# Start-up phase reworked: gain broadcast through the PE, earlier x and weight loads, GpSimd share of the weight split, warm-up matmuls spread out

A Trainium2 kernel in Tile, reviewed for correctness before it was run.

## The reference

~~~python
import jax, jax.numpy as jnp
from jax import lax
import numpy as np
D_MODEL = 1024
BATCH = 1
SEQ = 1024
DEPTH = 1
D_A = D_MODEL
G_A = 8
GROUP_A = D_A // G_A
CHUNK_A = 128
H_B = 8
DK_B = D_MODEL // H_B
DV_B = D_MODEL // H_B
D_B = H_B * DK_B
CHUNK_B = 64
D_FF = 4 * D_MODEL
IN_WIDTHS = (D_A, D_A, D_B, D_B, D_B, D_B, D_MODEL, D_MODEL)
N_IN = 2 * D_A + 4 * D_B + 2 * D_MODEL
EPS = 1e-6
kernel_name = 'hybrid_sgu_hgrn2_block'
def rms_norm(x, g):
    xf = x.astype(jnp.float32)
    y = xf * lax.rsqrt(jnp.mean(xf * xf, axis=-1, keepdims=True) + EPS)
    return (y * g.astype(jnp.float32)).astype(x.dtype)
def layer_norm(x, g, b):
    xf = x.astype(jnp.float32)
    mu = jnp.mean(xf, axis=-1, keepdims=True)
    xc = xf - mu
    y = xc * lax.rsqrt(jnp.mean(xc * xc, axis=-1, keepdims=True) + EPS)
    return (y * g.astype(jnp.float32) + b.astype(jnp.float32)).astype(x.dtype)
def spatial_gating(u, v, ln_g, ln_b, w_s, b_s):
    B, S, _ = v.shape
    v = layer_norm(v, ln_g, ln_b)
    v = v.reshape(B, S // CHUNK_A, CHUNK_A, G_A, GROUP_A)
    causal = jnp.tril(jnp.ones((CHUNK_A, CHUNK_A), dtype=bool))
    w = jnp.where(causal[None], w_s, jnp.zeros_like(w_s))
    mixed = jnp.einsum('gts,bnsgc->bntgc', w, v) + jnp.transpose(b_s)[None, None, :, :, None]
    return u * mixed.reshape(B, S, D_A)
def hgrn2_chunk_step(state, inputs):
    qc, lfc, kc, vc = inputs
    bcum = jnp.cumsum(lfc, axis=-2)
    causal = jnp.tril(jnp.ones((CHUNK_B, CHUNK_B), dtype=bool))[:, :, None]
    diff = bcum[..., :, None, :] - bcum[..., None, :, :]
    decay = jnp.where(causal, jnp.exp(jnp.where(causal, diff, 0.0)), 0.0)
    scores = jnp.einsum('bhtk,bhsk,bhtsk->bhts', qc, kc, decay)
    o_intra = jnp.einsum('bhts,bhsv->bhtv', scores, vc)
    o_inter = jnp.einsum('bhtk,bhkv->bhtv', qc * jnp.exp(bcum), state)
    b_last = bcum[..., -1:, :]
    new_state = (jnp.exp(b_last[..., 0, :])[..., None] * state
                 + jnp.einsum('bhsk,bhsv->bhkv', kc * jnp.exp(b_last - bcum), vc))
    return new_state, o_intra + o_inter
def hgrn2_mix(q_raw, f_raw, i_raw, g_raw, lb, norm_g):
    B, S, _ = q_raw.shape
    nc = S // CHUNK_B
    q = jax.nn.silu(q_raw.astype(jnp.float32))
    lbf = lb.astype(jnp.float32)
    log_f = jnp.logaddexp(jnp.log(lbf), jnp.log1p(-lbf) + jax.nn.log_sigmoid(f_raw.astype(jnp.float32)))
    k = -jnp.expm1(log_f)
    v = i_raw.astype(jnp.float32)
    def to_chunks(t, dh):
        return t.reshape(B, nc, CHUNK_B, H_B, dh).transpose(1, 0, 3, 2, 4)
    xs = (to_chunks(q, DK_B), to_chunks(log_f, DK_B), to_chunks(k, DK_B), to_chunks(v, DV_B))
    s0 = jnp.zeros((B, H_B, DK_B, DV_B), jnp.float32)
    _, o = lax.scan(hgrn2_chunk_step, s0, xs)
    o = o.transpose(1, 0, 3, 2, 4).reshape(B, S, H_B, DV_B)
    gate = jax.nn.silu(g_raw.astype(jnp.float32)).reshape(B, S, H_B, DV_B)
    o = rms_norm(o, norm_g) * gate
    return o.reshape(B, S, D_B).astype(q_raw.dtype)
def setup_inputs(seed: int = 0) -> dict:
    key = jax.random.key(seed)
    ks = jax.random.split(key, 20)
    f32 = jnp.float32
    def nrm(k, shape, scale):
        return jax.random.normal(k, shape, f32) * scale
    return {
        'x': jax.random.normal(ks[0], (BATCH, SEQ, D_MODEL), f32),
        'mix_norm_g': 1.0 + nrm(ks[1], (DEPTH, D_MODEL), 0.02),
        'w_in': nrm(ks[2], (DEPTH, D_MODEL, N_IN), D_MODEL ** -0.5),
        'sgu_norm_g': 1.0 + nrm(ks[3], (DEPTH, D_A), 0.02),
        'sgu_norm_b': nrm(ks[4], (DEPTH, D_A), 0.02),
        'w_spatial': nrm(ks[5], (DEPTH, G_A, CHUNK_A, CHUNK_A), CHUNK_A ** -0.5),
        'b_spatial': 1.0 + nrm(ks[6], (DEPTH, G_A, CHUNK_A), 0.02),
        'lower_bounds': nrm(ks[7], (DEPTH, D_B), 0.1),
        'hgrn_norm_g': 1.0 + nrm(ks[8], (DEPTH, DV_B), 0.02),
        'w_branch_a': nrm(ks[9], (DEPTH, D_A, D_MODEL), D_A ** -0.5),
        'w_branch_b': nrm(ks[10], (DEPTH, D_B, D_MODEL), D_B ** -0.5),
        'w_out': nrm(ks[11], (DEPTH, D_MODEL, D_MODEL), D_MODEL ** -0.5),
        'mlp_norm_g': 1.0 + nrm(ks[12], (DEPTH, D_MODEL), 0.02),
        'w_mlp_up': nrm(ks[13], (DEPTH, D_MODEL, D_FF), D_MODEL ** -0.5),
        'w_mlp_down': nrm(ks[14], (DEPTH, D_FF, D_MODEL), D_FF ** -0.5),
        'final_norm_g': 1.0 + nrm(ks[15], (D_MODEL,), 0.02),
    }
def reference(x, mix_norm_g, w_in, sgu_norm_g, sgu_norm_b, w_spatial, b_spatial, lower_bounds,
              hgrn_norm_g, w_branch_a, w_branch_b, w_out, mlp_norm_g, w_mlp_up, w_mlp_down,
              final_norm_g):
    lb_all = jnp.cumsum(jax.nn.softmax(lower_bounds.astype(jnp.float32), axis=0), axis=0)
    lb_all = lb_all - lb_all[0:1]
    for l in range(DEPTH):
        h = rms_norm(x, mix_norm_g[l])
        z = h @ w_in[l]
        parts = []
        start = 0
        for w in IN_WIDTHS:
            parts.append(z[..., start:start + w])
            start += w
        u, v, q_raw, f_raw, i_raw, g_raw, gate_a, gate_b = parts
        a = spatial_gating(jax.nn.gelu(u), jax.nn.gelu(v), sgu_norm_g[l], sgu_norm_b[l],
                           w_spatial[l], b_spatial[l])
        b = hgrn2_mix(q_raw, f_raw, i_raw, g_raw, lb_all[l], hgrn_norm_g[l])
        merged = (jax.nn.sigmoid(gate_a) * (a @ w_branch_a[l])
                  + jax.nn.sigmoid(gate_b) * (b @ w_branch_b[l]))
        x = x + merged @ w_out[l]
        h = rms_norm(x, mlp_norm_g[l])
        x = x + jnp.square(jax.nn.relu(h @ w_mlp_up[l])) @ w_mlp_down[l]
    return rms_norm(x, final_norm_g)
_first_inputs = setup_inputs
def setup_inputs(seed=0):
    import zlib
    import numpy as np
    out = dict(_first_inputs(seed))
    spreads = {}
    factors = {'mix_norm_g': 3.727,
     'sgu_norm_g': 52.606,
     'sgu_norm_b': 52.483,
     'b_spatial': 33.43,
     'hgrn_norm_g': 32.751,
     'mlp_norm_g': 15.075,
     'final_norm_g': 8.12}
    for name, (base, spread) in spreads.items():
        noise = np.random.default_rng([zlib.crc32(name.encode()), seed]).standard_normal(out[name].shape)
        drawn = base * np.exp(spread * noise) if base else spread * noise
        out[name] = __import__('jax').numpy.asarray(drawn.astype(out[name].dtype))
    for name, factor in factors.items():
        out[name] = (out[name] * factor).astype(out[name].dtype)
    return out
_narrow_inputs = setup_inputs
def setup_inputs(seed=0):
    out = dict(_narrow_inputs(seed))
    wider = {'sgu_norm_g': 4.99,
     'sgu_norm_b': 4.97,
     'b_spatial': 4.81,
     'hgrn_norm_g': 4.79,
     'final_norm_g': 3.18}
    for name, times in wider.items():
        mean = out[name].mean()
        out[name] = (mean + times * (out[name] - mean)).astype(out[name].dtype)
    return out
_drawn_inputs = setup_inputs
def setup_inputs(seed=0):
    import zlib
    import numpy as np
    out = dict(_drawn_inputs(seed))
    spreads = {}
    factors = {}
    for name, (base, spread) in spreads.items():
        noise = np.random.default_rng([zlib.crc32(name.encode()), seed]).standard_normal(out[name].shape)
        drawn = base * np.exp(spread * noise) if base else spread * noise
        out[name] = __import__('jax').numpy.asarray(drawn.astype(out[name].dtype))
    for name, factor in factors.items():
        out[name] = (out[name] * factor).astype(out[name].dtype)
    return out
~~~

## The kernel before

This version passed the check below.

Parts that the change does not touch are left out, as marked.

~~~python
import math
from contextlib import ExitStack, nullcontext
import numpy as np
import concourse.bass as bass
import concourse.tile as tile
from concourse import mybir
from concourse.masks import make_identity
from concourse._compat import with_exitstack
F32 = mybir.dt.float32
F32R = mybir.dt.float32r
U8 = mybir.dt.uint8
AF = mybir.ActivationFunctionType
ALU = mybir.AluOpType
PSUM = bass.MemoryType.PSUM
P = 128
T = 1024
D = 1024
NT = T // P
KD = D // P
NH = 8
NG = 8
FF = 4 * D
EPS = 1e-6
HALF = 512
TPH = HALF // P
LEVELS = (64, 32, 16, 8, 4, 2)
N_PLAIN = 1
HID = ("11", "12", "22", "S1", "S2", "S3", "S4")
DOWN = ((0,), (2, 4), (6, 8), (10, 12))
N_WARM = 20
GROUPS = ((64, 32, 16, 8), (1, 4, 2))
SUM_AT = 5
COL_U, COL_V, COL_Q, COL_F, COL_I, COL_G, COL_GA, COL_GB = [i * 1024 for i in range(8)]
@with_exitstack
def kernel_body(
    ctx: ExitStack,
    tc: tile.TileContext,
    x,
    mix_norm_g,
    w_in,
    sgu_norm_g,
    sgu_norm_b,
    w_spatial,
    b_spatial,
    lower_bounds,
    hgrn_norm_g,
    w_branch_a,
    w_branch_b,
    w_out,
    mlp_norm_g,
    w_mlp_up,
    w_mlp_down,
    final_norm_g,
    reset_row,
    level_masks,
    diag_mask,
    odd_mask,
    swap_mask,
    out,
):
    nc = tc.nc
    x2d = x[0]
    out2d = out[0]
    depth = lower_bounds.shape[0]
    dram = ctx.enter_context(tc.tile_pool(name="dram", bufs=1, space=bass.MemoryType.DRAM))
    def scratch(name):
        return dram.tile([D, T], F32, name=f"{name}_dram")
    def rows(t, j, half):
        return t[j * P:(j + 1) * P, half * HALF:(half + 1) * HALF]
    b_dram, m_dram, ga_dram, gb_dram, q_dram, g_dram = (
        scratch(n) for n in ("b", "m", "ga", "gb", "q", "g"))
    a_dram = dram.tile([2, 2, P, 2, 4, HALF], F32R, name="a_dram")
    v_dram = dram.tile([T, D], F32, name="v_dram")
    x1_dram = dram.tile([T, D], F32, name="x1_dram")
    op_dram = dram.tile([len(HID), FF // 256 - 2, P, HALF], F32, name="op_dram")
    hid_dram = dram.tile([HALF, T], F32, name="hid_dram")
    h21_dram = dram.tile([P, 2, 4, HALF], F32R, name="h21_dram")
    const = ctx.enter_context(tc.tile_pool(name="const", bufs=1))
    w4p = ctx.enter_context(tc.tile_pool(name="w4p", bufs=8))
    actp = ctx.enter_context(tc.tile_pool(name="actp", bufs=4))
    pad = ctx.enter_context(tc.tile_pool(name="pad", bufs=1, side="right"))
    pad.tile([P, 8], F32, name="pad")
    wpool = ctx.enter_context(tc.tile_pool(name="wpool", bufs=8, side="right"))
    stp = ctx.enter_context(tc.tile_pool(name="stp", bufs=8, side="right"))
    small = ctx.enter_context(tc.tile_pool(name="small", bufs=3, side="right"))
    pg = ctx.enter_context(tc.tile_pool(name="pg", bufs=4, space=PSUM))
    ps = ctx.enter_context(tc.tile_pool(name="ps", bufs=3, space=PSUM))
    pm = ctx.enter_context(tc.tile_pool(name="pm", bufs=1, space=PSUM))
    V = nc.vector
    ident = const.tile([P, P], F32, name="ident")
    make_identity(nc, ident)
    def mm(o, a, b, start, stop, skip=False):
        nc.tensor.matmul(o, lhsT=a, rhs=b, start=start, stop=stop, skip_group_check=skip)
    def act_copy(dst, src):
        return nc.scalar.activation(dst, src, AF.Copy)
    def sub(dst, a, b):
        V.tensor_tensor(out=dst, in0=a, in1=b, op=ALU.subtract)
    def add(dst, a, b):
        return V.tensor_tensor(out=dst, in0=a, in1=b, op=ALU.add)
    def mul(dst, a, b):
        V.tensor_tensor(out=dst, in0=a, in1=b, op=ALU.mult)
    def split(hi, lo, src):
        act_copy(hi, src)
        sub(lo, src, hi.bitcast(F32))
    def exp_table(after=None):
        with tc.high_priority():
            if after is None:
                nc.scalar.preload_act_table_set("natural_log_exp_and_others")
            else:
                with tc.issue_after(after.ins):
                    nc.scalar.preload_act_table_set("natural_log_exp_and_others")
    exp_table()
    def stage(shape=(P, HALF)):
        return stp.tile(list(shape), F32, name="st", tag="st")
    def stage2(shape=(P, HALF)):
        return wpool.tile(list(shape), F32, name="st2", tag="wt", bufs=3)
    def pbank():
        return pg.tile([P, HALF], F32, name="o", tag="g")
    def pbank2(shape=(P, HALF)):
        return ps.tile(list(shape), F32, name="o2", tag="s")
    def load_g(src, pool):
        t = pool.tile([P, D], F32, name="g_bc", bufs=1)
        nc.gpsimd.dma_start(t, src.partition_broadcast(P))
        return t
    def load_raw(src, n1, n2):
        raw = wpool.tile([P, n1, n2], F32, name="wraw", tag="wraw", bufs=2)
        nc.sync.dma_start(raw, src)
        return raw
    def wsplit(src, pool=None, bufs=None):
        n1, n2 = src.shape[1:]
        hi, lo = ((pool or w4p).tile([P, n1, n2], F32R, name=n, tag="w4", bufs=bufs) for n in ("whi", "wlo"))
        split(hi, lo, src)
        return hi, lo
    def cols(w2d, c0, n):
        return w2d[:, c0:c0 + n].rearrange("(k p) c -> p k c", p=P)
    def weights_T(w2d, c0):
        raw = load_raw(cols(w2d, c0, 256), KD, 256)
        return [wsplit(raw[:, :, c * P:(c + 1) * P]) for c in range(2)]
    def weights_N512(w2d, c0):
        ws = []
        for kb in range(2):
            raw = load_raw(w2d[kb * 512:(kb + 1) * 512, c0:c0 + HALF].rearrange("(k p) c -> p k c", p=P), 4, HALF)
            ws += [wsplit(raw[:, 2 * i:2 * i + 2, :]) for i in range(2)]
        return ws
    def gemm_T(o, w, act, half):
        hi, lo = w
        for k in range(KD):
            q = act[k // 4][half]
            kk = k % 4
            mm(o, hi[:, k, :], q[:, 0, kk, :], k == 0, False)
            mm(o, hi[:, k, :], q[:, 1, kk, :], False, False)
            mm(o, lo[:, k, :], q[:, 0, kk, :], False, k == KD - 1)
    def gemm_N(o, ws, kper, act, t):
        half, tt = t // TPH, (t % TPH) * P
        for k in range(KD):
            q = act[k // 4][half]
            kk = k % 4
            hi, lo = ws[k // kper]
            ki = k % kper
            a_hi = q[:, 0, kk, tt:tt + P]
            a_lo = q[:, 1, kk, tt:tt + P]
            mm(o, a_hi, hi[:, ki, :], k == 0, False)
            mm(o, a_hi, lo[:, ki, :], False, False)
            mm(o, a_lo, hi[:, ki, :], False, k == KD - 1)
    def operands(w2d, c0):
        raw = load_raw(cols(w2d, c0, 256), KD, 256)
        b11, b12 = raw[:, 0:4, 0:P], raw[:, 0:4, P:256]
        b21, b22 = raw[:, 4:8, 0:P], raw[:, 4:8, P:256]
        def tmp():
            return wpool.tile([P, 4, P], F32, name="wt", tag="wt", bufs=3)
        def op(src):
            o = w4p.tile([P, 2, 4, P], F32R, name="wop", tag="w4")
            split(o[:, 0], o[:, 1], src)
            return o
        w11 = op(b11)
        t1, t2 = tmp(), tmp()
        sub(t1, b12, b11)
        sub(t2, b22, t1)
        w2 = op(t2)
        w1 = op(t1)
        yield w11, w2, w1
        t3 = tmp()
        sub(t3, b22, b12)
        w3 = op(t3)
        w21 = op(b21)
        t4 = tmp()
        sub(t4, b21, t2)
        yield w3, w21, op(t4), op(b22)
    def prod(o, w, a, first):
        for k in range(4):
            mm(o, w[:, 0, k, :], a[:, 0, k, :], first and k == 0, False, not first)
            mm(o, w[:, 0, k, :], a[:, 1, k, :], False, False, not first)
            mm(o, w[:, 1, k, :], a[:, 0, k, :], False, k == 3, not first)
    summed = None
    def winograds(sets, A):
        nonlocal summed
        sets = list(sets)
        gen = operands(*sets[0][:2])
        first = next(gen)
        for i, (_, _, out_cb, *mid) in enumerate(sets):
            w11, w2, w1 = first
            w3, w21, w4, w22 = next(gen)
            pa, pb, pd = pbank(), pbank(), pbank2()
            prod(pa, w11, A["11"], True)
            s1 = stage()
            act_copy(s1, pa)
            prod(pb, w2, A["S2"], True)
            u2 = stage()
            summed = add(u2, pb, s1)
            prod(pd, w1, A["S1"], True)
            for f in mid:
                f()
            prod(pb, w3, A["S3"], False)
            u3 = stage()
            add(u3, pb, s1)
            if i + 1 < len(sets):
                gen = operands(*sets[i + 1][:2])
                first = next(gen)
            prod(pa, w21, A["12"], False)
            out_cb(0, 0, pa, None)
            add(u3, pd, u3)
            out_cb(1, 1, u3, u3)
# ... lines 223 to 228 left out
    def quarter():
        return actp.tile([P, 2, 4, HALF], F32R, name="aq", tag="aq")
    def part(A, n, sel, shape, eng):
        f = stage(shape)
        eng.tensor_tensor(out=f, in0=sel(A[n], 0).bitcast(F32), in1=sel(A[n], 1).bitcast(F32), op=ALU.add)
        return f
    def put(A, n, sel, f):
        split(sel(A[n], 0), sel(A[n], 1), f)
    def sums(A, sel, shape):
        f21 = part(A, "21", sel, shape, V)
        s2 = part(A, "22", sel, shape, V)
        add(s2, f21, s2)
        put(A, "S1", sel, s2)
        f11 = part(A, "11", sel, shape, nc.gpsimd)
        sub(s2, s2, f11)
        put(A, "S2", sel, s2)
        sub(f11, f11, f21)
        put(A, "S3", sel, f11)
    def sum4(A, sel, shape):
        s2 = part(A, "S2", sel, shape, V)
        f12 = part(A, "12", sel, shape, nc.gpsimd)
        sub(f12, f12, s2)
        put(A, "S4", sel, f12)
    def sum_rows(A, t, kept):
        tt = (t % TPH) * P
        shape = (P, 4, P)
        def sel(q, i):
            return q[:, i, :, tt:tt + P]
        f1, p2 = kept
        if t >= TPH:
            add(f1, p2, f1)
            put(A, "S1", sel, f1)
        else:
            s2 = part(A, "S1", sel, shape, nc.gpsimd)
            sub(s2, s2, f1)
            put(A, "S2", sel, s2)
            sub(s2, p2, s2)
            put(A, "S4", sel, s2)
            f21 = part(A, "21", sel, shape, nc.gpsimd)
            sub(f1, f1, f21)
            put(A, "S3", sel, f1)
    def rsqrt_eps(ms, n):
        v = small.tile([P, n], F32, name="rv", tag=f"rv{n}")
        V.tensor_scalar(v, ms, EPS, None, ALU.add)
        y = small.tile([P, n], F32, name="ry", tag=f"ry{n}")
        nc.scalar.activation(y, v, AF.Ln)
        nc.scalar.activation(y, y, AF.Exp, scale=-0.5)
        w = small.tile([P, n], F32, name="rw", tag=f"rw{n}")
        mul(w, y, y)
        mul(w, w, v)
        V.tensor_scalar(w, w, -0.5, 1.5, ALU.mult, ALU.add)
        mul(y, y, w)
        return y
    def rms_scale(xs, tmp):
        ms = small.tile([P, 2], F32, name="ms")
        for c in range(2):
            nc.scalar.activation(tmp, xs[c], AF.Square, scale=1.0 / math.sqrt(D), accum_out=ms[:, c:c + 1])
        me, v, y, w = (small.tile([P, 1], F32, name=n) for n in ("me", "rv1", "ry1", "rw1"))
        V.tensor_scalar(me, ms[:, 0:1], EPS, None, ALU.add)
        nc.scalar.activation(y, ms[:, 1:2], AF.Ln, bias=me)
        nc.scalar.activation(y, y, AF.Exp, scale=-0.5)
        add(v, ms[:, 1:2], me)
        V.scalar_tensor_tensor(w, y, v, y, ALU.mult, ALU.mult)
        V.tensor_scalar(w, w, -0.5, 1.5, ALU.mult, ALU.add)
        return y, w
    def rms_norm(xs, g_bc, outs):
        y, w = rms_scale(xs, outs[1])
        rs = small.tile([P, 1], F32, name="rs")
        mul(rs, y, w)
        for c in range(2):
            V.scalar_tensor_tensor(outs[c], xs[c], rs, g_bc[:, c * HALF:(c + 1) * HALF], ALU.mult, ALU.mult)
    def norm_transpose(xs, g_bc, quarters, t, keep=False):
        h = [xs[0], stage()]
        rms_norm(xs, g_bc, h)
        half, tt = t // TPH, (t % TPH) * P
        for kq in range(2):
            pt = pbank2((P, 4, P))
            for j in range(4):
                nc.tensor.transpose(pt[:, j, :], h[kq][:, j * P:(j + 1) * P], ident)
            q = quarters[kq][half]
            split(q[:, 0, :, tt:tt + P], q[:, 1, :, tt:tt + P], pt)
            if keep and kq == 0:
                f1 = stage2((P, 4, P))
                act_copy(f1, pt)
        if keep:
            return f1, pt
    def load_split(dst, src, half):
        raw = load_raw(src[:, half * HALF:(half + 1) * HALF].rearrange("(k p) t -> p k t", p=P), 4, HALF)
        for k in range(0, 4, 2):
            split(dst[:, 0, k:k + 2], dst[:, 1, k:k + 2], raw[:, k:k + 2])
    idle = pbank()
    ones = stage((P, P))
    V.memset(ones, 1.0)
    for i in range(N_WARM):
        mm(idle[:, 0:P], ones, ones, True, True)
    w2 = w_in[0]
    with tc.tile_pool(name="sp", bufs=1) as sp:
        A = {n: quarter() for n in ("21", "11", "12", "22")}
        for n in ("S1", "S2", "S3"):
            A[n] = sp.tile([P, 2, 4, HALF], F32R, name=f"op{n}")
        hq = [[A["11"], A["21"]], [A["12"], A["22"]]]
        with tc.tile_pool(name="p0", bufs=3) as p0:
            g_bc = load_g(mix_norm_g[0], p0)
            for t in range(NT):
                xt = p0.tile([P, D], F32, name="xt")
                nc.sync.dma_start(xt, x2d[t * P:(t + 1) * P, :])
                if t == 1:
                    ws = weights_N512(w2, COL_V)
                norm_transpose([xt[:, 0:HALF], xt[:, HALF:D]], g_bc, hq, t)
        def column(src, name):
            t = const.tile([P, src.shape[-1] // P], F32, name=name)
            nc.gpsimd.dma_start(t, src.rearrange("(c p) -> p c", p=P), allow_slow_non_contiguous=True)
            return t
        lng = column(sgu_norm_g[0], "lng")
        lnb = column(sgu_norm_b[0], "lnb")
        hng = column(hgrn_norm_g[0], "hng")
        V.tensor_scalar(hng, hng, -0.5, None, ALU.mult)
        eps_c = const.tile([P, 1], F32, name="eps_c")
        V.memset(eps_c, EPS)
        lbx = const.tile([P, depth, NH], F32, name="lbx")
        for l in range(depth):
            nc.gpsimd.dma_start(lbx[:, l, :], lower_bounds[l].rearrange("(c p) -> p c", p=P),
                                allow_slow_non_contiguous=True)
        lbm, lbs, lb0, lb, l1m, oml, laa, l1a, al1 = (
            const.tile([P, NH], F32, name=n)
            for n in ("lbm", "lbs", "lb0", "lb", "l1m", "oml", "laa", "l1a", "al1"))
        V.tensor_copy(lbm, lbx[:, 0, :])
        for l in range(1, depth):
            V.tensor_tensor(out=lbm, in0=lbm, in1=lbx[:, l, :], op=ALU.max)
        for l in range(depth):
            sub(lbx[:, l, :], lbx[:, l, :], lbm)
        nc.scalar.activation(lbx, lbx, AF.Exp)
        V.tensor_copy(lbs, lbx[:, 0, :])
        for l in range(1, depth):
            add(lbs, lbs, lbx[:, l, :])
        V.reciprocal(lbs, lbs)
        mul(lb0, lbx[:, 0, :], lbs)
        sub(lb, lb0, lb0)
        V.tensor_scalar(oml, lb, -1.0, 1.0, ALU.mult, ALU.add)
        nc.scalar.activation(l1m, oml, AF.Ln)
        V.tensor_scalar(laa, lb, 2.0 ** -63, None, ALU.max)
        nc.scalar.activation(laa, laa, AF.Ln)
        V.tensor_scalar(l1a, lb, 0.0, -1e30, ALU.is_le, ALU.mult)
        add(laa, laa, l1a)
        sub(l1a, l1m, laa)
        sub(al1, laa, l1m)
        st6 = const.tile([P, NT, 2, 6], F32, name="st6")
        mv = const.tile([P, NT, 2], F32, name="mv")
        def v_block(c, ws, t):
            o = pbank()
            gemm_N(o, ws, 2, hq, t)
            vt = stage()
            last = nc.scalar.activation(vt, o, AF.Gelu_apprx_tanh)
            V.bn_stats(st6[:, t, c, :], vt)
            if c == 1:
                V.bn_aggr(mv[:, t, :], st6[:, t])
            nc.gpsimd.dma_start(v_dram[t * P:(t + 1) * P, c * HALF:(c + 1) * HALF], vt)
            return last
        def sel(kk):
            return lambda q, i: q[:, i, kk, :]
        for t in range(NT):
            v_block(0, ws, t)
            if t == SUM_AT:
                sums(A, sel(0), (P, HALF))
        vps = ExitStack()
        vp = vps.enter_context(tc.tile_pool(name="vp", bufs=1))
        wT = vp.tile([P, NG, P], F32, name="wT")
        bsb = vp.tile([P, NG, P], F32, name="bsb")
        ones = vp.tile([P, P], F32, name="ones")
        V.memset(ones, 1.0)
        nc.gpsimd.dma_start(wT, w_spatial[0].rearrange("g t s -> t g s"))
        nc.gpsimd.dma_start(bsb, b_spatial[0].partition_broadcast(P))
        nc.gpsimd.affine_select(out=wT, in_=wT, compare_op=ALU.is_ge, fill=0.0, base=0,
                                pattern=[[0, NG], [-1, P]], channel_multiplier=1)
        def spatial(gq):
            wg = wT[:, gq * 4:gq * 4 + 4, :]
            pt = pbank2((P, 4, P))
            for j in range(4):
                nc.tensor.transpose(pt[:, j, :], wg[:, j, :], ident)
            act_copy(wg, pt)
        def spatial_sums(gq):
            rsum = pbank2((P, 4, P))
            mm(rsum, ones, wT[:, gq * 4:gq * 4 + 4, :], True, True)
            for j in range(4):
                g = gq * 4 + j
                V.scalar_tensor_tensor(bsb[:, g, :], rsum[:, j, :], lnb[:, g:g + 1], bsb[:, g, :],
                                       ALU.mult, ALU.add)
        ws = weights_N512(w2, COL_V + HALF)
        for i, t in enumerate((4, 5, 6, 7, 0, 1, 2, 3)):
            last = v_block(1, ws, t)
            if i < 3:
                sums(A, sel(i + 1), (P, HALF))
# ... lines 421 to 424 left out
            if i == 1:
                nc.gpsimd.dma_start(h21_dram, A["21"])
            if i == 4:
                A["S4"] = quarter()
            if i >= 4:
                sum4(A, sel(i - 4), (P, HALF))
        exp_table(last)
        rsv = rsqrt_eps(mv[:, :, 1], NT)
        def func_out(j, func, dst):
            def cb(ct, half, src, buf):
                nonlocal last
                s = buf if buf is not None else stage()
                last = nc.scalar.activation(s, src, func)
                nc.gpsimd.dma_start(rows(dst, 2 * j + ct, half), s)
            return cb
        with vps:
            vts = {}
            def load_v(j, half):
                vt = vts[j, half] = vp.tile([P, TPH, 256], F32, name="vt", bufs=3)
                nc.sync.dma_start(vt, v_dram[half * HALF:(half + 1) * HALF, j * 256:(j + 1) * 256]
                                  .rearrange("(n p) c -> p n c", p=P))
            def normalise(j, half):
                with tc.issue_after(summed.ins):
                    for n in range(TPH):
                        v, t = vts[j, half][:, n, :], half * TPH + n
                        V.tensor_scalar(v, v, mv[:, t, 0:1], rsv[:, t:t + 1], ALU.subtract, ALU.mult)
            def gate_a(j):
                store = func_out(j, AF.Sigmoid, ga_dram)
# ... lines 453 to 457 left out
            def gate_out(j):
                def cb(ct, half, src, buf):
                    g = 2 * j + ct
                    u = buf if buf is not None else stage()
                    nc.scalar.activation(u, src, AF.Gelu_apprx_tanh)
                    mx = pm.tile([P, TPH, P], F32, name="mx", tag="m")
                    for n in range(TPH):
                        mm(mx[:, n, :], vts[j, half][:, n, ct * P:(ct + 1) * P], wT[:, g, :], True, True)
                    if (ct, half) == (1, 0):
                        for n in (2 * j + 3, 2 * j + 4):
# ... lines 468 to 470 left out
                    V.scalar_tensor_tensor(a, mx, lng[:, g:g + 1],
                                           bsb[:, g:g + 1, :].broadcast_to([P, TPH, P]), ALU.mult, ALU.add)
                    mul(u, a.rearrange("p a b -> p (a b)"), u)
                    hi, lo = (stp.tile([P, HALF], F32R, name="ar", tag="st") for _ in range(2))
                    split(hi, lo, u)
                    for i, s in enumerate((hi, lo)):
                        nc.gpsimd.dma_start(a_dram[g // 4, half, :, i, g % 4, :], s)
                return cb
            for n in range(3):
                load_v(n // 2, n % 2)
            sets = []
            for j in range(4):
                sets += [(w2, COL_GA + j * 256, gate_a(j)), (w2, COL_U + j * 256, gate_out(j), lambda j=j: normalise(j, 1))]
            for col, func, dst in ((COL_GB, AF.Copy, gb_dram), (COL_Q, AF.Silu, q_dram), (COL_G, AF.Silu, g_dram)):
                sets += [(w2, col + j * 256, func_out(j, func, dst)) for j in range(4)]
            winograds(sets, A)
        h21 = quarter()
        nc.gpsimd.dma_start(h21, h21_dram)
        hq = [[A["11"], h21], [A["12"], A["22"]]]
        exp_table(last)
    with tc.tile_pool(name="hp", bufs=2) as hp:
        rmask = hp.tile([P, HALF], F32, name="rmask", bufs=1)
        nc.gpsimd.dma_start(rmask, reset_row.partition_broadcast(P))
        lmask = hp.tile([P, 4, 2, 32], U8, name="lmask", bufs=1)
        dmask = hp.tile([P, TPH, 32], U8, name="dmask", bufs=1)
        omask = hp.tile([P, TPH, 16], U8, name="omask", bufs=1)
        smask = hp.tile([P, 2, 32], U8, name="smask", bufs=1)
        def mask_in(dst, src):
            mt = stage((P, *src.shape[1:]))
            nc.gpsimd.dma_start(mt, src)
            V.tensor_copy(dst, mt)
        mask_in(lmask, level_masks)
        mask_in(dmask, diag_mask)
        mask_in(omask, odd_mask)
        mask_in(smask, swap_mask)
        scb = [hp.tile([P, TPH, P], F32, name=f"sc{i}", bufs=1) for i in range(2)]
        blk = [hp.tile([P, 2 + TPH, 32], F32, name=f"blk{i}", bufs=1) for i in range(2)]
        for s in scb + blk:
            nc.gpsimd.memset(s, 0.0)
        def q_parts(qt):
            q = qt.rearrange("p a (r c) -> p a r c", c=48)
            return q[:, :, :, 0:32], q[:, :, :, 32:48]
        def gate_inputs(h, wf, half):
            o = pbank()
            gemm_T(o, wf, hq, half)
            t1 = stage()
            nc.scalar.activation(t1, o, AF.Abs)
            nc.scalar.activation(t1, t1, AF.Exp, scale=-1.0)
            nc.scalar.activation(t1, t1, AF.Ln, bias=1.0)
            ls = stage()
            V.scalar_tensor_tensor(ls, o, 0.0, t1, ALU.min, ALU.subtract)
            k = hp.tile([P, TPH, P], F32, name="k", bufs=2)
            kf = k.rearrange("p a b -> p (a b)")
            V.scalar_tensor_tensor(t1, o, -1.0, ls, ALU.mult, ALU.add)
            nc.scalar.activation(kf, t1, AF.Exp, bias=l1m[:, h:h + 1])
            d = stage()
# ... lines 527 to 530 left out
            b = hp.tile([P, TPH + 2, P], F32, name="b", bufs=2)
            bf = b[:, 0:TPH, :].rearrange("p a b -> p (a b)")
            V.tensor_tensor_scan(bf, rmask, ls, 0.0, ALU.mult, ALU.add)
            act_copy(b[:, TPH:, :], b[:, 0:2, :])
            nb = hp.tile([P, TPH, P], F32, name="nb", bufs=2)
            V.scalar_tensor_tensor(nb.rearrange("p a b -> p (a b)"), t1, l1m[:, h:h + 1], bf,
                                   ALU.add, ALU.subtract)
            qt = hp.tile([P, TPH, 192], F32, name="qt", bufs=2)
            q2 = hp.tile([P, TPH, P], F32, name="q2", bufs=2)
            qd = rows(q_dram, h, half).rearrange("p (a b) -> p a b", b=P)
            q4, qodd = q_parts(qt)
            nc.sync.dma_start(q4, qd.rearrange("p a (r c) -> p a r c", c=32))
            nc.sync.dma_start(q2[:, 0:2, :], qd[:, 2:4, :])
            nc.sync.dma_start(q2[:, 2:4, :], qd[:, 0:2, :])
            nc.scalar.activation(qodd, ls.rearrange("p (a r n two) -> p a r n two", a=TPH, r=4, two=2)[:, :, :, :, 1],
                                 AF.Exp)
            V.tensor_tensor(out=qodd, in0=qodd, op=ALU.mult,
                            in1=q4.rearrange("p a r (n two) -> p a r n two", two=2)[:, :, :, :, 1])
            gt = hp.tile([P, HALF], F32, name="gt", bufs=2)
            nc.sync.dma_start(gt, rows(g_dram, h, half))
            return k, b, nb, qt, q2, gt
        state = {}
        def core(h, half, k, b6, nb, qx, qs, g, iv):
# ... lines 554 to 556 left out
            eb = hp.tile([P, TPH, P], F32, name="eb", bufs=1)
# ... lines 558 to 561 left out
            def level_z(c):
                z = hp.tile([P, TPH, P], F32, name="z", tag="z", bufs=4)
                z0, z1 = halves(z, c)
                swap = c < 32
                b0, _ = halves(b, c)
                s0, s1 = halves(bs if swap else b, c)
                n0, _ = halves(nb, c)
                if swap:
                    q1 = halves(qs, c)[1]
                elif c == 64:
                    q1 = q4[:, :, 2:4, :]
                else:
                    q1 = q4.rearrange("p a (n two) c -> p a n two c", two=2)[:, :, :, 1, :]
                shape = list(b0.shape)
                V.tensor_tensor(out=z0, in0=b0[:, :, :, c - 1:c].broadcast_to(shape), in1=n0, op=ALU.add)
                V.tensor_tensor(out=z1, in0=s1, in1=s0[:, :, :, c - 1:c].broadcast_to(shape), op=ALU.subtract)
                nc.scalar.activation(z, z, AF.Exp)
                if c == 64:
                    z1 = z[:, :, 64:P].rearrange("p a (r c) -> p a r c", c=32)
                V.tensor_tensor(out=z1, in0=z1, in1=q1, op=ALU.mult)
                return z
            def diagonal(_):
                p1 = ps.tile([P, TPH, 48], F32, name="p1", tag="s")
                for n in range(TPH):
                    for r in range(0, P, 32):
                        mm(p1[r:r + 32, n, :], k[:, n, r:r + 32], qx[:, n, r // 32 * 48:r // 32 * 48 + 48], True, True)
                V.copy_predicated(bk[:, 2:, :], dmask, p1[:, :, 0:32])
                V.copy_predicated(bk[:, 2:, :].rearrange("p a (n two) -> p a n two", two=2)[:, :, :, 1], omask,
                                  p1[:, :, 32:48])
            def level_64(z):
                p1 = ps.tile([P, 512], F32, name="p1", tag="s")
                for n in range(TPH):
                    mm(p1[0:64, n * 64:(n + 1) * 64], z[:, n, 0:64], z[:, n, 64:P], True, True)
                nc.scalar.activation(sc[0:64, :, 64:128], p1[0:64, 0:256].rearrange("p (a b) -> p a b", b=64), AF.Copy)
            def level_32(z):
                p1 = ps.tile([P, 512], F32, name="p1", tag="s")
                for n in range(TPH):
                    for m in range(2):
                        z0 = m * 64
                        mm(p1[z0:z0 + 32, n * 32:(n + 1) * 32], z[:, n, z0:z0 + 32], z[:, n, z0 + 32:z0 + 64], True, True)
                for z0 in (0, 64):
                    nc.scalar.activation(sc[z0:z0 + 32, :, z0 + 32:z0 + 64],
                                         p1[z0:z0 + 32, 0:128].rearrange("p (a b) -> p a b", b=32), AF.Copy)
            def level_block(c, z):
                p1 = ps.tile([P, 64], F32, name="p1", tag="s")
                for n in range(2):
                    for r in range(0, P, 32):
                        mm(p1[r:r + 32, n * 32:(n + 1) * 32], z[:, n, r:r + 32], z[:, n + 2, r:r + 32], True, True)
                dst = bk.rearrange("p a b -> p (a b)")[:, 0:2 * (64 + c)]
                dst = dst.rearrange("p (i x) -> p i x", i=2)[:, :, 0:64]
                V.copy_predicated(dst.rearrange("p i (n two c) -> p i n two c", two=2, c=c)[:, :, :, 0, :],
                                  lmask[:, LEVELS.index(c) - 2].rearrange("p i (n c) -> p i n c", c=c),
                                  p1.rearrange("p (n two c) -> p two n c", two=2, c=c))
            for group in GROUPS:
                zs = [level_z(c) if c > 1 else None for c in group]
                for c, z in zip(group[::-1], zs[::-1]):
                    if c == 1:
# ... lines 619 to 621 left out
                    elif c == 32:
                        level_32(z)
                    else:
                        level_block(c, z)
            if tails:
                head_norm()
            bt = hp.tile([P, 2, 32], F32, name="bt", bufs=1)
# ... lines 629 to 632 left out
            ke = hp.tile([P, TPH, P], F32, name="ke", bufs=1)
# ... lines 634 to 636 left out
            V.tensor_tensor(out=qe.rearrange("p a (r c) -> p a r c", c=32), in0=q4,
                            in1=eb.rearrange("p a (r c) -> p a r c", c=32), op=ALU.mult)
            pke = ps.tile([P, TPH, P], F32, name="pke", tag="s")
            for n in range(TPH):
                nc.tensor.transpose(pke[:, n, :], ke[:, n, :], ident)
            ken = hp.tile([P, TPH, P], F32, name="ken", bufs=1)
            nc.scalar.activation(ken, pke, AF.Copy)
            po = pm.tile([P, TPH, P], F32, name="po", tag="m")
            for n in range(TPH):
                t = half * TPH + n
                S = state.get(h)
                mm(po[:, n, :], sc[:, n, :], iv[:, t, :], True, S is None)
                if S is not None:
                    mm(po[:, n, :], qe[:, n, :], S, False, True)
                if t < NT - 1:
                    pst = ps.tile([P, P], F32, name="pst", tag="s")
                    mm(pst, ken[:, n, :], iv[:, t, :], True, True)
                    S2 = hp.tile([P, P], F32, name="S", bufs=2)
                    if S is None:
                        V.tensor_copy(S2, pst)
                    else:
                        V.scalar_tensor_tensor(S2, S, eb[:, n, P - 1:P], pst, ALU.mult, ALU.add)
                    state[h] = S2
            tails.append((h, half, g, po))
        tails = []
        def head_norm():
            h, half, g, o = tails.pop(0)
            bt = stage((P, TPH, P))
            ms, rr, r2 = (small.tile([P, TPH], F32, name=n) for n in ("hms", "hr", "hr2"))
# ... lines 666 to 670 left out
            mul(r2, rr, rr)
            V.scalar_tensor_tensor(r2, ms, EPS, r2, ALU.add, ALU.mult)
            V.scalar_tensor_tensor(r2, r2, -3.0, rr, ALU.add, ALU.mult)
            V.tensor_tensor(out=bt, in0=o, in1=r2.rearrange("p (a b) -> p a b", b=1).broadcast_to([P, TPH, P]), op=ALU.mult)
            pt = ps.tile([P, TPH, P], F32, name="pbt", tag="s")
# ... lines 676 to 679 left out
        ivs, wfs, gates = {}, {}, {}
        def values(iv, ws, t):
            o = pbank()
            gemm_N(o[:, 0:256], ws, 4, hq, t)
            act_copy(iv[:, t, :], o[:, 0:256])
        def prepare(h):
            if h % 2 == 0:
                raw = load_raw(cols(w2, COL_I + h * P, 256), KD, 256)
                ws = [wsplit(raw[:, 4 * i:4 * i + 4, :]) for i in range(2)]
                iv = hp.tile([P, NT, 256], F32, name="iv", bufs=2)
# ... lines 690 to 722 left out
    with tc.tile_pool(name="rp", bufs=4) as rp:
        def quarter2():
            return rp.tile([P, 2, 4, HALF], F32R, name="aq2", tag="aq2")
# ... lines 726 to 752 left out
        for c in range(2):
            cs = slice(c * HALF, (c + 1) * HALF)
            ws = weights_N512(w_out[0], c * HALF)
            if c == 1:
                A = {}
# ... lines 758 to 818 left out
    with tc.tile_pool(name="dp", bufs=2) as dp:
        gf = load_g(final_norm_g, dp)
        acc = [dp.tile([P, D], F32, name=f"acc{t}", bufs=1) for t in range(NT)]
        acc_e = [dp.tile([P, HALF], F32, name=f"acc_e{t}", bufs=1) for t in range(TPH)]
        def banks():
# ... lines 824 to 826 left out
            return [pbank2() for _ in range(3)] + [pm.tile([P, HALF], F32, name="o3", tag="m")]
        def down_products(js):
            def load_a(n, j):
                a = w4p.tile([P, 2, HALF], F32, name="araw", tag="w4")
                nc.sync.dma_start(a, op_dram[HID.index(n), j:j + 2].rearrange("j p t -> p j t"))
                return a
            def load_w(c, j):
# ... lines 834 to 836 left out
                else:
                    raw = dp.tile([P, 2, D], F32, name="wraw2", bufs=2)
                    nc.sync.dma_start(raw, src)
                return raw[:, :, 0:HALF], raw[:, :, HALF:D]
            def op(a, w):
# ... lines 842 to 844 left out
                return o
            def product(bs, n, ws, first, dst):
                for i, (j, w) in enumerate(zip(js, ws)):
                    o = op(load_a(n, j), w)
# ... lines 849 to 879 left out
            for i in range(len(js)):
                sub(b11[i], b12[i], b11[i])
                sub(b12[i], b22[i], b12[i])
                t2.append(w4p.tile([P, 2, HALF], F32, name="t2", tag="w4"))
# ... lines 884 to 931 left out
_INS = ['x', 'mix_norm_g', 'w_in', 'sgu_norm_g', 'sgu_norm_b', 'w_spatial', 'b_spatial', 'lower_bounds',
        'hgrn_norm_g', 'w_branch_a', 'w_branch_b', 'w_out', 'mlp_norm_g', 'w_mlp_up', 'w_mlp_down',
        'final_norm_g']
def _constants():
# ... lines 936 to 938 left out
    for c in LEVELS[2:]:
# ... lines 940 to 942 left out
        masks.append(np.stack([np.tile(mt[:, low], (1, 2)), np.tile(m[:, ~low], (1, 2))], axis=1))
# ... lines 944 to 952 left out
def kernel(**inputs):
# ... lines 954 to 958 left out
    for name, a in named:
        a = np.ascontiguousarray(a)
        arrays[f"in_{name}_dram"] = a
        args.append(nc.dram_tensor(f"in_{name}_dram", a.shape, mybir.dt.from_np(a.dtype), kind="ExternalInput").ap())
    o = nc.dram_tensor("out_0_dram", (1, T, D), F32, kind="ExternalOutput").ap()
# ... lines 964 to 968 left out
~~~

## The change

The change shortens the kernel's first microseconds. The `mix_norm_g` row is loaded once and broadcast to 128 partitions by a one-row matmul with ones. The first token tile reads that result straight from PSUM, and later tiles read an SBUF copy. The x tiles and the first `w_in` block are queued earlier, half of the low-part subtractions move to GpSimd, and the small column loads go behind the fourth x tile on the sync queue. The warm-up matmuls are split into three batches, so the PE stays busy around the broadcast and the first transposes.

~~~diff
--- before.py
+++ after.py
@@ -26,9 +26,8 @@
 LEVELS = (64, 32, 16, 8, 4, 2)
 N_PLAIN = 1
 HID = ("11", "12", "22", "S1", "S2", "S3", "S4")
 DOWN = ((0,), (2, 4), (6, 8), (10, 12))
-N_WARM = 20
 GROUPS = ((64, 32, 16, 8), (1, 4, 2))
 SUM_AT = 5
 COL_U, COL_V, COL_Q, COL_F, COL_I, COL_G, COL_GA, COL_GB = [i * 1024 for i in range(8)]
 @with_exitstack
@@ -89,20 +88,21 @@
     V = nc.vector
     ident = const.tile([P, P], F32, name="ident")
     make_identity(nc, ident)
     def mm(o, a, b, start, stop, skip=False):
-        nc.tensor.matmul(o, lhsT=a, rhs=b, start=start, stop=stop, skip_group_check=skip)
+        return nc.tensor.matmul(o, lhsT=a, rhs=b, start=start, stop=stop, skip_group_check=skip)
     def act_copy(dst, src):
         return nc.scalar.activation(dst, src, AF.Copy)
     def sub(dst, a, b):
         V.tensor_tensor(out=dst, in0=a, in1=b, op=ALU.subtract)
     def add(dst, a, b):
         return V.tensor_tensor(out=dst, in0=a, in1=b, op=ALU.add)
     def mul(dst, a, b):
         V.tensor_tensor(out=dst, in0=a, in1=b, op=ALU.mult)
-    def split(hi, lo, src):
-        act_copy(hi, src)
-        sub(lo, src, hi.bitcast(F32))
+    def split(hi, lo, src, lo_on=None):
+        last = act_copy(hi, src)
+        (lo_on or V).tensor_tensor(out=lo, in0=src, in1=hi.bitcast(F32), op=ALU.subtract)
+        return last
     def exp_table(after=None):
         with tc.high_priority():
             if after is None:
                 nc.scalar.preload_act_table_set("natural_log_exp_and_others")
@@ -125,12 +125,12 @@
     def load_raw(src, n1, n2):
         raw = wpool.tile([P, n1, n2], F32, name="wraw", tag="wraw", bufs=2)
         nc.sync.dma_start(raw, src)
         return raw
-    def wsplit(src, pool=None, bufs=None):
+    def wsplit(src, pool=None, bufs=None, lo_on=None):
         n1, n2 = src.shape[1:]
         hi, lo = ((pool or w4p).tile([P, n1, n2], F32R, name=n, tag="w4", bufs=bufs) for n in ("whi", "wlo"))
-        split(hi, lo, src)
+        split(hi, lo, src, lo_on)
         return hi, lo
     def cols(w2d, c0, n):
         return w2d[:, c0:c0 + n].rearrange("(k p) c -> p k c", p=P)
     def weights_T(w2d, c0):
@@ -295,50 +295,85 @@
         y, w = rms_scale(xs, outs[1])
         rs = small.tile([P, 1], F32, name="rs")
         mul(rs, y, w)
         for c in range(2):
-            V.scalar_tensor_tensor(outs[c], xs[c], rs, g_bc[:, c * HALF:(c + 1) * HALF], ALU.mult, ALU.mult)
+            g = g_bc[c] if isinstance(g_bc, list) else g_bc[:, c * HALF:(c + 1) * HALF]
+            V.scalar_tensor_tensor(outs[c], xs[c], rs, g, ALU.mult, ALU.mult)
     def norm_transpose(xs, g_bc, quarters, t, keep=False):
         h = [xs[0], stage()]
         rms_norm(xs, g_bc, h)
         half, tt = t // TPH, (t % TPH) * P
         for kq in range(2):
             pt = pbank2((P, 4, P))
             for j in range(4):
-                nc.tensor.transpose(pt[:, j, :], h[kq][:, j * P:(j + 1) * P], ident)
+                last = nc.tensor.transpose(pt[:, j, :], h[kq][:, j * P:(j + 1) * P], ident)
             q = quarters[kq][half]
-            split(q[:, 0, :, tt:tt + P], q[:, 1, :, tt:tt + P], pt)
+            last_split = split(q[:, 0, :, tt:tt + P], q[:, 1, :, tt:tt + P], pt)
             if keep and kq == 0:
                 f1 = stage2((P, 4, P))
                 act_copy(f1, pt)
         if keep:
             return f1, pt
+        return last, last_split
     def load_split(dst, src, half):
         raw = load_raw(src[:, half * HALF:(half + 1) * HALF].rearrange("(k p) t -> p k t", p=P), 4, HALF)
         for k in range(0, 4, 2):
             split(dst[:, 0, k:k + 2], dst[:, 1, k:k + 2], raw[:, k:k + 2])
     idle = pbank()
     ones = stage((P, P))
     V.memset(ones, 1.0)
-    for i in range(N_WARM):
-        mm(idle[:, 0:P], ones, ones, True, True)
+    def warm(n, after=None):
+        for i in range(n):
+            with tc.issue_after(after.ins) if after else nullcontext():
+                mm(idle[:, 0:P], ones, ones, True, True)
+    warm(10)
     w2 = w_in[0]
     with tc.tile_pool(name="sp", bufs=1) as sp:
         A = {n: quarter() for n in ("21", "11", "12", "22")}
         for n in ("S1", "S2", "S3"):
             A[n] = sp.tile([P, 2, 4, HALF], F32R, name=f"op{n}")
         hq = [[A["11"], A["21"]], [A["12"], A["22"]]]
         with tc.tile_pool(name="p0", bufs=3) as p0:
-            g_bc = load_g(mix_norm_g[0], p0)
+            row_g = p0.tile([1, D], F32, name="row_g", tag="xt")
+            nc.sync.dma_start(row_g, mix_norm_g[0:1, :])
+            g_bc = p0.tile([P, D], F32, name="g_bc", bufs=1)
+            g_ps = [pbank(), pm.tile([P, HALF], F32, name="g_ps", tag="m")]
+            for c in range(2):
+                g_mm = mm(g_ps[c], ones[0:1, :], row_g[:, c * HALF:(c + 1) * HALF], True, True)
+            warm(8, g_mm)
+            xts = []
+            def load_x():
+                t = len(xts)
+                xts.append(p0.tile([P, D], F32, name="xt", tag="xt"))
+                x_in = nc.sync.dma_start(xts[t], x2d[t * P:(t + 1) * P, :])
+                return x_in
+            for _ in range(2):
+                load_x()
+            raws = [load_raw(w2[kb * 512:(kb + 1) * 512, COL_V:COL_V + HALF].rearrange("(k p) c -> p k c", p=P),
+                             4, HALF) for kb in range(2)]
+            ws = []
             for t in range(NT):
-                xt = p0.tile([P, D], F32, name="xt")
-                nc.sync.dma_start(xt, x2d[t * P:(t + 1) * P, :])
+                if t >= 2:
+                    x_dma = load_x()
+                    if t == 3:
+                        x_in = x_dma
+                xt = xts[t]
                 if t == 1:
-                    ws = weights_N512(w2, COL_V)
-                norm_transpose([xt[:, 0:HALF], xt[:, HALF:D]], g_bc, hq, t)
+                    for c in range(2):
+                        act_copy(g_bc[:, c * HALF:(c + 1) * HALF], g_ps[c])
+                    for raw in raws:
+                        for i in range(2):
+                            eng = nc.gpsimd if i else V
+                            ws.append(wsplit(raw[:, 2 * i:2 * i + 2, :], lo_on=eng))
+                last, last_split = norm_transpose([xt[:, 0:HALF], xt[:, HALF:D]], g_ps if t == 0 else g_bc, hq, t)
+                if t == 0:
+                    warm(3, last)
+        def late(dst, src):
+            with tc.issue_after(x_in.ins):
+                nc.sync.dma_start(dst, src.rearrange("(c p) -> p c", p=P), allow_slow_non_contiguous=True)
         def column(src, name):
             t = const.tile([P, src.shape[-1] // P], F32, name=name)
-            nc.gpsimd.dma_start(t, src.rearrange("(c p) -> p c", p=P), allow_slow_non_contiguous=True)
+            late(t, src)
             return t
         lng = column(sgu_norm_g[0], "lng")
         lnb = column(sgu_norm_b[0], "lnb")
         hng = column(hgrn_norm_g[0], "hng")
@@ -346,10 +381,9 @@
         eps_c = const.tile([P, 1], F32, name="eps_c")
         V.memset(eps_c, EPS)
         lbx = const.tile([P, depth, NH], F32, name="lbx")
         for l in range(depth):
-            nc.gpsimd.dma_start(lbx[:, l, :], lower_bounds[l].rearrange("(c p) -> p c", p=P),
-                                allow_slow_non_contiguous=True)
+            late(lbx[:, l, :], lower_bounds[l])
         lbm, lbs, lb0, lb, l1m, oml, laa, l1a, al1 = (
             const.tile([P, NH], F32, name=n)
             for n in ("lbm", "lbs", "lb0", "lb", "l1m", "oml", "laa", "l1a", "al1"))
         V.tensor_copy(lbm, lbx[:, 0, :])
~~~

## The check

The check is the build for the chip, then a run in the instruction-level simulator with its race detector on. The run must end, and the outputs must be finite and agree with the reference within bounds. The ways it can end:

A. it passes
B. a data race: two accesses to the same memory (SBUF, PSUM or DRAM) that nothing orders, a PSUM bank conflict among them
C. a semaphore race: a wait that different increments can meet, or an increment or clear that is not ordered with a wait and can change what the wait sees
D. deadlock or hang: instructions wait on each other for ever, whether the build finds the cycle, the simulator stops, or the run times out
E. NaN or inf turns up in an output or on the way
F. wrong values: finite, but they differ from the reference by more than the check allows
G. a read of memory that was never written or still holds another tile's data, or an access out of bounds
H. the build refuses the kernel: no space, an operand or instruction that the hardware rules do not allow, or a check of the builder such as low-precision accumulation
I. the chip stops the program with an error

## The review, before the run

**Slots of tag "xt" (3).** `row_g`, `xts[0]` and `xts[1]` take the three slots. `xts[2]` needs the slot of `row_g`, whose only readers are the two broadcast matmuls. Those depend only on the row DMA and on `ones`. `xts[3]` waits for the transposes of tile 0 and `xts[4]` for those of tile 1. Tile 1 needs `g_bc`, copied by ACT from `g_ps`. ACT may also be waiting for `raws`, but both raw DMAs are queued ahead of `xts[2]`. No cycle. The largest tile of the tag is still [P, D], so p0 keeps its 16 KiB per partition.

**PSUM.** The pools hold 4 + 3 + 1 = 8 banks. `idle` and `g_ps[0]` take two of tag "g", and `g_ps[1]` takes the only "m" bank. The next user of "m" is `mx` in `gate_out`, long after the copies at t == 1. `idle` is last written by `warm(3, last)` at t == 0, and `g_ps[0]` is last read at t == 1. `v_block` still has two free "g" banks before that. Each broadcast matmul fills one full bank of 512 fp32 with start and stop set, so every element read has been written. PE, VectorE and ScalarE touch `g_ps` one after another through tile dependencies, so no bank collision is left open.

**Broadcast operands.** `ones[0:1, :]` is [1, 128] and `row_g[:, c * HALF:(c + 1) * HALF]` is [1, 512], both starting at partition 0. The result is [128, 512], and each value is 1.0·g in fp32. `spatial_sums` already uses fp32 ones in this way. At t == 0 the VectorE instruction has one PSUM tensor input, `g`; `xs[c]` and `rs` are in SBUF. This respects the Trainium skill's PSUM page, which allows one PSUM tensor input per VectorE instruction.

**Which gain each tile reads.** Tile 0 gets `g_ps`, a list, which the new `isinstance` test handles. For t == 1 both `act_copy(g_bc...)` calls are traced before `norm_transpose`. No tile reads `g_bc` before it is written.

**Weights.** Two raw tiles fill the two "wraw" slots. Four `wsplit` calls make eight "w4" tiles in eight slots. The order kb 0, i 0 and 1, then kb 1 matches `weights_N512`, so `gemm_N(o, ws, 2, hq, t)` indexes the same k blocks.

**GpSimd subtraction.** `raw`, `hi` and `lo` are all in SBUF, so the PSUM ban does not apply. `hi` comes from ACT and `lo` goes to PE, both tracked by Tile. What is new is a GpSimd instruction with an F32R output. The visible GpSimd arithmetic wrote F32 only. The operand form is otherwise that of the VectorE version. A different rounding of `lo` would be far below the error of the product. This place deserves the least trust, and the danger would be a refusal at build.

**Column loads.** `late` copies [128, 8] or [128, 1] from strided DRAM on the sync queue. That is 1024 four-byte runs at most, 64 per engine with k = 16, far under the 65,535 limit on the Trainium skill's DMA page. It is neither a cast nor a transpose. `x_in` is set in the outer body at t == 3; the `x_in` inside `load_x` is a separate local. The edge goes to an earlier DMA on the same engine, and the tile whose slot that DMA needs, `xts[0]`, is used by nothing that waits for a column load, so no cycle can form here. The VectorE and ACT readers wait for the DMA as before.

**Names and returns.** `nullcontext` is imported. `warm` is called three times, all before `ones` is rebound to the vp tile. `idle` and `ones` are not recycled in between: only one further `stage()` call and one further `pbank()` call happen before the last warm batch. `norm_transpose(keep=True)` still returns `f1, pt`. The removed `N_WARM` has no other use in the visible code.

**Numerics.** The gain, products and splits are mathematically unchanged. No new exponent or division appears.

Chances: A 88, B 2, C 1, D 2, E 1, F 1, G 1, H 4, I 0.

Forecast: A

## The result

The version passed the check. It also gave the right result on a Trainium2 chip.

## Which parts matter

Each of these was run through the same check:

- the change without its part at lines 331 to 351 (from `g_bc = load_g(mix_norm_g[0], p0)`) of the kernel before: passed the check

## Why

The version passed, so this explains why each risky place holds. One ablation was run: reverting everything from `g_bc = load_g(mix_norm_g[0], p0)` through the column and lower-bound loads (lines 331 to 351 of the kernel before) while keeping the other edits. It passed too. No run isolates a failing line.

**Rotation of tag "xt".** Three slots serve nine tiles. In code order, `row_g` takes the first, and the two `load_x()` calls before the loop take the others. `xts[2]` then needs a freed slot, and the readers of `row_g`, the two broadcast matmuls, come earlier in the code and need only the row load and `ones`. Later loads wait for a tile that an earlier trip has finished. The raw weight loads own the two "wraw" slots and stand before `xts[2]`, so ACT's wait for `raws` does not hang on any x slot.

**Gain source.** At t == 0 the scaling reads `g_ps`, selected by `isinstance(g_bc, list)`. At t == 1 both `act_copy(g_bc[:, c * HALF:(c + 1) * HALF], g_ps[c])` calls precede `norm_transpose` in the code. Each broadcast matmul fills a whole bank with start and stop set, so the copies read only written elements. Moving the copies below the call would let tile 1 read `g_bc` before its first write. Not run.

**PSUM.** The pools use 4 + 3 + 1 = 8 banks. `idle` and `g_ps[0]` hold two of the four "g" banks, and both are finished at t == 0 and t == 1. `g_ps[1]` holds the only "m" bank until the copies at t == 1, and `mx` asks for it only in `gate_out`. VectorE and ScalarE both read `g_ps`. Two reads have no data dependency, so what keeps them apart is Tile's serialising of accesses to one bank.

**Warm-up operands.** `ones` is the first "st" tile and the eight norm trips add one each, so trip t = 7 brings the ninth tile for eight slots. The last `warm` call stands at t == 0, well before that, and before the name `ones` is bound to the `vp` tile.

**Split on GpSimd.** `(lo_on or V).tensor_tensor(...)` goes to GpSimd only from `wsplit(raw[:, 2 * i:2 * i + 2, :], lo_on=eng)`, where source, `hi` and `lo` are in SBUF. The build accepted the F32R output. Passing the same engine in `norm_transpose`, whose source `pt` is in PSUM, would break the rule that GpSimd cannot touch PSUM. Not run.

**Weight order.** Raw tiles in order kb, halves in order i, give four pairs in the order that `gemm_N(o, ws, 2, hq, t)` indexes with `k // 2`. Exchanging the loops would pair wrong k blocks and give finite wrong values. Not run.

**Column loads.** `late` orders them behind `x_in`, a load earlier on the same sync engine, so the edge points backwards. Their readers wait on the data as before.

The evidence does not settle whether the start became faster, nor whether GpSimd and VectorE round `lo` alike bit for bit. It shows only that the result stays within the bounds.

## On a chip

A simulator pass alone would leave open whether the reads of `g_ps` by VectorE and ScalarE, and the GpSimd subtraction into F32R, behave the same on the chip. The PSUM page of the Trainium skill says that two engines in one bank and quadrant at the same time raise an error, reads against reads included, so that ordering matters there. The reported right result on a Trainium2 chip covers these places for that run, but says nothing of speed.

## The review in hindsight

The forecast was right. What decided it was counting the three "xt" slots with `row_g` as first holder and noting that the raw loads stand ahead of `xts[2]`, together with the bank count and the position of the copies before `norm_transpose` at t == 1. Choosing the GpSimd output in F32R as the least trusted place was reasonable, since no visible GpSimd arithmetic had written that type; the build accepted it.

Two steps were thinner than they read. "PE, VectorE and ScalarE touch `g_ps` one after another through tile dependencies" skips over the fact that the VectorE and ScalarE accesses are both reads, which no data dependency orders; the argument needs Tile's serialising per bank. "A different rounding of `lo` would be far below the error of the product" came without a number. Neither changed the outcome.

## What to carry to other kernels

When a start-up phase is rearranged, count the slots of every shared tag again, with any new short-lived tile as first holder, and check that whatever releases a slot does not wait on a load that a dependency or a fixed order keeps behind the one that needs it. When one instruction moves to GpSimd, check for each caller that all operands are in SBUF. When two engines only read the same PSUM bank, ask what orders them, because two reads make no data dependency between them.
